# A change to a kernel

A Trainium2 kernel in raw Bass. Each change is traced through the code before it is run; then its result is given, and at the end why.

## The inputs

From the reference program:

~~~python
D_MODEL = 1024
BATCH = 1
SEQ = 512
DEPTH = 1
GRID_W = 64
CTX_LEN = 256
EPS = 1e-6
NA_HEADS = 8
HEAD_DIM = 64
NA_WIDTH = NA_HEADS * HEAD_DIM
NA_ROWS = 8
NA_COLS = 16
ROPE_THETA = 10000.0
SSD_HEADS = 8
SSD_HEAD_DIM = 64
SSD_WIDTH = SSD_HEADS * SSD_HEAD_DIM
SSD_GROUPS = 2
SSD_STATE = 128
SSD_CONV = 3
SSD_CHUNK = 128
GN = SSD_GROUPS * SSD_STATE
XBC_WIDTH = SSD_WIDTH + 2 * GN
MIX_WIDTH = NA_WIDTH + SSD_WIDTH
IN_WIDTH = 3 * NA_WIDTH + SSD_WIDTH + XBC_WIDTH + 2 * SSD_HEADS
D_FF = 2816
FFN_CONV = 3
N_MIXERS = 2
ATT_Q_HEADS = 16
ATT_KV_HEADS = 4
ATT_GROUP = ATT_Q_HEADS // ATT_KV_HEADS
ATT_HEAD_DIM = 64
WINDOW = 128
ATT_BLOCK = 128
REL_BUCKETS = 32
REL_MAX_DIST = 128
RET_HEADS = 4
RET_QK_DIM = D_MODEL // RET_HEADS
RET_V_DIM = 2 * RET_QK_DIM
RET_CHUNK = 128
ROPE_BASE = 10000.0
FFN_HIDDEN = -(-8 * D_MODEL // (3 * 256)) * 256
_drawn_inputs = setup_inputs
def setup_inputs(seed=0):
    out = dict(first_inputs(seed))
    for name, value in second_inputs(seed + 1).items():
        if name != "x":
            out[name + "_2"] = value
    return out
def setup_inputs(seed=0):
    import zlib
    import numpy as np
    out = dict(_drawn_inputs(seed))
    spreads = {}
    factors = {'ctx': 17.372,
     'rpb': 7.085,
     'ssd_conv_b': 8.0,
     'ssd_d': 8.0,
     'ffn_conv_b': 8.0,
     'att_sink_2': 8.0,
     'mix_norm_pre_2': 4.493,
     'mix_norm_post_2': 3.291,
     'ffn_norm_pre_2': 3.019,
     'ffn_norm_post_2': 4.415,
     'c_ctx': 5.075}
    for name, (base, spread) in spreads.items():
        noise = np.random.default_rng([zlib.crc32(name.encode()), seed]).standard_normal(out[name].shape)
        drawn = base * np.exp(spread * noise) if base else spread * noise
        out[name] = __import__('jax').numpy.asarray(drawn.astype(out[name].dtype))
    for name, factor in factors.items():
        out[name] = (out[name] * factor).astype(out[name].dtype)
    return out
~~~

## The kernel

This version passes the check below. Parts that the changes do not touch are left out, as marked.

~~~python
from contextlib import ExitStack
import concourse.bass as bass
import numpy as np
from concourse import mybir
ALU = mybir.AluOpType
ACT = mybir.ActivationFunctionType
F32 = mybir.dt.float32
F32R = mybir.dt.float32r
AX_X = mybir.AxisListType.X
P = 128
D = 1024
DC = D // P
S = 512
CTX = 256
ROWS = 8
EPS = 1e-6
NA_HEADS = 8
# ... lines 18 to 23 left out
NEG = -1e30
BLK = 2048
B_IN, B_OUT, B_UP, B_DOWN = 0, 12, 16, 38
# ... lines 27 to 32 left out
KEY_COL = [0, 8, 24, 32]
VARIANT = [0, 1, 1, 2]
VAR_AT = [16, 8, 0]
WT = 48
PCOL, _at = {}, 0
for _n, _w in [("norm1", 8), ("norm2", 8), ("final", 8), ("mixpre", 8), ("mixpost", 8), ("ffnpre", 8),
               ("ffnpost", 8), ("ssdnorm", 4), ("conv", 32), ("d", 4), ("fconv", 4 * FC), ("adab", 48),
               ("adab2", 48), ("cvec", 16), ("c2", 8), ("sink", 16), ("dtb", 1), ("alog", 1), ("relb", 16)]:
    PCOL[_n] = (_at, _w)
# ... lines 42 to 57 stand in the diff
class Chain:
    def __init__(self, eng, sem):
        self.eng, self.sem, self.n, self.turn = eng, sem, 0, 0
    def __call__(self, ins):
        self.n += 1
        ins.then_inc(self.sem, 1)
        self.eng.wait_ge(self.sem, self.n + self.turn)
    def loop(self, i, per):
        self.turn, self.per, self.at = i * per, per, self.n
    def end(self, turns):
        assert self.n - self.at == self.per, (self.n - self.at, self.per)
        self.n, self.turn = self.at + self.per * turns, 0
def build(nc, T):
    es = ExitStack()
    with es:
        def sb(name, shape, dt=F32):
            return es.enter_context(nc.sbuf_tensor(name, shape, dt))
        def sem(name):
            return es.enter_context(nc.semaphore(name))
        ps = [es.enter_context(nc.psum_tensor(f"bank{i}", [P, 512], F32)) for i in range(8)]
# ... lines 78 to 80 left out
        h_hi = sb("h_hi", [P, DC, S], F32R)
        h_lo = sb("h_lo", [P, DC, S], F32R)
        ada = sb("ada_ring", [P, 2 * BLK])
        arena = sb("arena", [P, ARENA])
# ... lines 85 to 87 left out
        small = sb("small", [P, 1024])
        cdec = sb("chunk_decay", [P, 96])
        ysq_buf = sb("y_squares", [P, S])
        def view(tensor, at, *dims):
            v = tensor[:, at:at + int(np.prod(dims))]
            if len(dims) == 2:
                return v.rearrange("p (a b) -> p a b", b=dims[1])
            if len(dims) == 3:
                return v.rearrange("p (a b c) -> p a b c", b=dims[1], c=dims[2])
            return v
        def view4(tensor, at, a, b, c):
            return tensor[:, at:at + a * b * c].rearrange("p (a b c) -> p a b c", b=b, c=c)
        def A(at, *dims):
            return view(arena, at, *dims)
        def par_(name, rows=P):
            return par[0:rows, PCOL[name][0]:PCOL[name][0] + PCOL[name][1]]
        def con_(name):
            return con[:, CCOL[name][0]:CCOL[name][0] + CCOL[name][1]]
        ident, trif, trib, ones = con_("ident"), con_("trif"), con_("trib"), con_("ones")
# ... lines 107 to 109 left out
        modb = view(small, 64, 32)
        gain2 = view(small, 96, DC)
        mod2 = view(small, 104, 48)
# ... lines 113 to 121 stand in the diff
        wend = view(small, 904, 2, 48)
        par_in, con_in, x_in, ctx_in, wdt_in, x_again, cs_in, con2_in = map(sem, (
            "par_in", "con_in", "x_in", "ctx_in", "wdt_in", "x_again", "cs_in", "con2_in"))
        raw_in = [sem(f"raw_in{s}") for s in range(2)]
        ada_in = [sem(f"ada_in{s}") for s in range(2)]
        row_in = [sem(f"row_in{s}") for s in range(4)]
        hi_done, lo_done = sem("hi_done"), sem("lo_done")
        half_used = sem("half_used")
        tile_free = sem("tile_free")
        z_done = sem("z_done")
        ctx_done, ctx_free = sem("ctx_done"), sem("ctx_free")
        silu_done, ada_used = sem("silu_done"), sem("ada_used")
        row_done, row_out, modt_done, mod_ready = sem("row_done"), sem("row_out"), sem("modt_done"), sem("mod_ready")
        dve_ch = sem("dve_chain")
        sq_done, sq_used, mean_done = sem("sq_done"), sem("sq_used"), sem("mean_done")
        xn_done, aff_done, h_low, hctx_ready = sem("xn_done"), sem("aff_done"), sem("h_low"), sem("hctx_ready")
        tap_done, tap_silu = sem("tap_done"), sem("tap_silu")
        dt_done, dt_act, dt_dve = sem("dt_done"), sem("dt_act"), sem("dt_dve")
        tr_done, tr_even, tr_odd = sem("tr_done"), sem("tr_even"), sem("tr_odd")
        col_done, modb_ready = sem("col_done"), sem("modb_ready")
        brow_done, brow_sb, brow_out, copies_out = sem("brow_done"), sem("brow_sb"), sem("brow_out"), sem("copies_out")
        bias_in, bias2_in = sem("bias_in"), sem("bias2_in")
        down_done, down_free = sem("down_done"), sem("down_free")
# ... lines 145 to 152 stand in the diff
                                           "dmin", "dexp", "e", "bcf", "m", "y", "yf", "yz", "sq", "mean", "root", "yn", "hi", "lo")}
        brow_dram = nc.dram_tensor("bias_rows", (16, 512), F32, kind="Internal").ap()
        copies_dram = nc.dram_tensor("bias_copies", (16, P, 512), F32, kind="Internal").ap()
        block = es.enter_context(nc.Block())
        row_slot = [ada[:, 0:BLK], ada[:, BLK:], A(A_ACC1, BLK), A(A_ACC1 + BLK, BLK)]
# ... lines 158 to 164 stand in the diff
        cosT, sinT, tmp = A(A_COS, S), A(A_SIN, S), A(A_TMP, 4, 512)
# ... lines 166 to 173 stand in the diff
            eng.dma_start(ada[:, s * BLK:(s + 1) * BLK], src).then_inc(ada_in[s], 16)
        def load_block(sp, b, off=0, wait_pe=False):
# ... lines 176 to 186 left out
        def low(pool, b, off=0):
# ... lines 188 to 190 left out
            for q in range(4):
                part = slice(q * 512, q * 512 + 512)
                last = nc.gpsimd.tensor_tensor(w_lo[b % 2][:, part], w_raw[b % 2][:, part], w_hi[b % 2][:, part], ALU.subtract)
            last.then_inc(lo_done, 1)
        def chunk_products(b, ft, bank, k):
            hi, lo = (w[b % 2][:, :].rearrange("p (f k n) -> p f k n", f=2, k=DC) for w in (w_hi, w_lo))
# ... lines 197 to 199 left out
        def products(pe, b, ft, bank, off=0):
# ... lines 201 to 248 left out
        def squares(act, r, c, src, buf, n=S):
# ... lines 250 to 253 left out
        def add_squares(dve, r, c, buf, n=S):
# ... lines 255 to 265 left out
        def mean(pe, r, buf, bank, n=S):
# ... lines 267 to 269 left out
                last = nc.tensor.matmul(ps[bank][:, t:t + 1], s[:, t * P:(t + 1) * P], con_("mean")[:, 0:1], start=True, stop=True)
            last.then_inc(mean_done, 1)
        def root(act, r, bank, n=S):
# ... lines 273 to 277 left out
        def spread(pe, r, bank, n=S, of=None):
# ... lines 279 to 283 left out
        def affine(act, m, gain, shift, xn, hb):
            for c in range(DC):
# ... lines 286 to 291 left out
                nc.scalar.activation(hb[:, c % 2, :], src, ACT.Identity, bias=shift(c),
                                     scale=gain(c)).then_inc(aff_done, 1)
        def normalise(dve, m, src, xn, hb, bank):
            for c in range(DC + 1):
# ... lines 296 to 300 left out
                if c >= 1:
                    dve.wait_ge(aff_done, 8 * m + c)
                    nc.vector.tensor_tensor(h_lo[:, c - 1, :], hb[:, (c - 1) % 2, :], h_hi[:, c - 1, :],
                                            ALU.subtract).then_inc(h_low, 1)
# ... lines 305 to 308 left out
        wdt_ready, hctx_scaled, xr_done, v2_done, v2_free, mod2_ready, wdt_h, vwin_ready = map(sem, (
            "wdt_ready", "hctx_scaled", "xr_done", "v2_done", "v2_free", "mod2_ready", "wdt_h", "vwin_ready"))
        F_OUT, F_UP, F_QKV, F_O, F_UP2 = 20, 28, 72, 84, 92
# ... lines 312 to 318 stand in the diff
        for c in range(2):
            TR.append(([vcT[:, f, c * 128:(c + 1) * 128] for f in range(4)], vctx[:, c, :]))
# ... lines 321 to 323 left out
        for c in range(0, 6, 2):
            src = [(bT, k * 128) if k < 4 else (bcT, (k - 4) * 128) for k in (c, c + 1)]
# ... lines 326 to 454 stand in the diff
        vt2, vtok2 = view(ada, 0, 2, 512), view4(ada, 1024, 4, 4, 128)
        def span2(G):
            g, t = G // 4, G % 4
            lo, hi = max(t - 1, 0), min(t + 1, 3) + 1
# ... lines 459 to 461 left out
        def attention2_pe(pe):
            s = at2
            def scores(G, hq):
                g, t, lo, hi = span2(G)
                u = 4 * G + hq
                if u >= 3:
                    pe.wait_ge(s["probs"], u - 2)
                nc.tensor.matmul(ps[u % 3][:, 0:128 * (hi - lo)], q2[:, 2 * g + hq // 2, t * 128:(t + 1) * 128],
                                 k2[:, g, hq % 2, lo * 128:hi * 128], start=True, stop=True).then_inc(s["scores"], 1)
            def turn(G, hq):
                g, t, lo, hi = span2(G)
                pe.wait_ge(s["norm"], 4 * G + hq + 1)
                if G:
                    pe.wait_ge(*((s["pt_act"], 3 * G - 2 + hq) if hq < 3 else (s["pt_dve"], G)))
                for kb in range(hi - lo):
                    part = slice(kb * 128, (kb + 1) * 128)
                    last = nc.tensor.transpose(ps[3 + hq][:, part], prob2[:, (4 * G + hq) % 8, part], ident)
                last.then_inc(s["ptr"], 1)
            def weigh(G):
                g, t, lo, hi = span2(G)
                pe.wait_ge(s["pt_act"], 3 * G + 3)
                pe.wait_ge(s["pt_dve"], G + 1)
                if G:
                    pe.wait_ge(s["olo"], 2 * G)
                for kb in range(hi - lo):
                    last = nc.tensor.matmul(ps[7][:, :], vtok2[:, lo + kb, g, :], pt2[:, G % 2, kb, :],
                                            start=kb == 0, stop=kb == hi - lo - 1)
                last.then_inc(s["pv"], 1)
# ... lines 490 to 507 left out
            def exp(G, hq):
                g, t, lo, hi = span2(G)
                u = 4 * G + hq
                act.wait_ge(s["nmax"], u + 1)
                if u >= 8:
                    act.wait_ge(s["ptr"], u - 7)
                w = 128 * (hi - lo)
                nc.scalar.activation(prob2[:, u % 8, 0:w], ps[u % 3][:, 0:w], ACT.Exp, scale=-1.0, bias=neg_max[:, u % 16:u % 16 + 1],
                                     accum_out=row_sum[:, u % 16:u % 16 + 1]).then_inc(s["probs"], 1)
            def copy(G, hq):
                g, t, lo, hi = span2(G)
                u = 4 * G + hq
                act.wait_ge(s["ptr"], u + 1)
                if G >= 2:
                    act.wait_ge(s["pv"], G - 1)
                n = hi - lo
                nc.scalar.activation(pt2[:, G % 2, 0:n, hq * 128:(hq + 1) * 128],
                                     ps[3 + hq][:, 0:128 * n].rearrange("p (k q) -> p k q", k=n), ACT.Copy).then_inc(s["pt_act"], 1)
            def out_high(G):
                g, t, lo, hi = span2(G)
                act.wait_ge(s["pv"], G + 1)
                for odd in range(2):
                    nc.scalar.activation(h_hi[64 * odd:64 * odd + 64, 2 * g:2 * g + 2, t * 128:(t + 1) * 128],
                                         heads2(ps[7], odd), ACT.Copy).then_inc(s["ohi"], 1)
# ... lines 532 to 553 left out
            def top(G, hq):
                g, t, lo, hi = span2(G)
                u, w, off = 4 * G + hq, 128 * (hi - lo), (1 - (t - lo)) * 128
                dve.wait_ge(s["scores"], u + 1)
                h = 4 * g + hq
                nc.vector.tensor_tensor_reduce(out=ps[u % 3][:, 0:w], in0=ps[u % 3][:, 0:w], in1=b2[:, h, off:off + w], scale=-1.0,
                                               scalar=neg_sink[:, h:h + 1], op0=ALU.add, op1=ALU.min,
                                               accum_out=neg_max[:, u % 16:u % 16 + 1]).then_inc(s["nmax"], 1)
# ... lines 562 to 566 left out
            def inverse(G):
                four = slice(4 * (G % 4), 4 * (G % 4) + 4)
                dve.wait_ge(s["sinke"], G + 1)
                link(nc.vector.tensor_tensor(row_sum[:, four], row_sum[:, four], sink_e[:, four], ALU.add))
                nc.vector.reciprocal(row_inv[:, four], row_sum[:, four]).then_inc(s["rinv"], 1)
            def out_low(G):
                g, t, lo, hi = span2(G)
                for odd in range(2):
                    dve.wait_ge(s["ohi"], 2 * G + odd + 1)
                    to = (slice(64 * odd, 64 * odd + 64), slice(2 * g, 2 * g + 2), slice(t * 128, (t + 1) * 128))
                    nc.vector.tensor_tensor(h_lo[to], heads2(ps[7], odd), h_hi[to], ALU.subtract).then_inc(s["olo"], 1)
            def copy(G):
                g, t, lo, hi = span2(G)
                u, n = 4 * G + 3, hi - lo
                dve.wait_ge(s["ptr"], u + 1)
                if G >= 2:
                    dve.wait_ge(s["pv"], G - 1)
                nc.vector.tensor_copy(pt2[:, G % 2, 0:n, 384:512],
                                      ps[6][:, 0:128 * n].rearrange("p (k q) -> p k q", k=n)).then_inc(s["pt_dve"], 1)
# ... lines 586 to 601 left out
        def attention2_pool(pool):
            s = at2
            for G in range(NG):
                g, t, lo, hi = span2(G)
# ... lines 606 to 625 left out
            return v.rearrange("p (g e) i -> p g e i", g=2)
        def chunk_of(v, c):
# ... lines 628 to 634 stand in the diff
                if n >= 2:
                    pool.wait_ge(sd["st"], n - 1)
                w = wend[:, d, c * 8:(c + 1) * 8].unsqueeze(2).to_broadcast([P, 8, 64])
# ... lines 638 to 649 left out
            y_gate(pool, 3)
        def y_gate(pool, c):
# ... lines 652 to 658 stand in the diff
                if n >= 2:
                    pe.wait_ge(sd["stf"], n - 1)
# ... lines 661 to 664 left out
            def sums(c):
# ... lines 666 to 671 left out
                for d in range(2):
# ... lines 673 to 675 left out
                    for h in range(HEADS):
                        col = dtok[:, c, 16 + 8 * d + h:17 + 8 * d + h]
# ... lines 678 to 697 left out
                    last = nc.tensor.matmul(ps[7][:, c:c + 1], y_sq[:, f, :], con_("mean512")[:, 0:1], start=f == 0, stop=f == 3)
# ... lines 699 to 814 left out
        def _(sp):
            sp.dma_start(par[:], T["par"]).then_inc(par_in, 16)
            for k in range(8):
# ... lines 818 to 820 left out
                if k == 1:
                    sp.dma_start(con[:], T["con"]).then_inc(con_in, 16)
                    sp.dma_start(wdt[:], T["wdt"]).then_inc(wdt_in, 16)
                if k == 3:
                    sp.dma_start(X, T["x"].rearrange("p (c n) -> p c n", c=DC)).then_inc(x_in, 16)
                if k == 6:
                    load_block(sp, 0)
            sp.dma_start(HC, T["ctx"].rearrange("p (c n) -> p c n", c=DC)).then_inc(ctx_in, 16)
            load_block(sp, 1)
            load_ada(sp, T["ada1"][8], 8)
# ... lines 831 to 837 stand in the diff
            sp.dma_start(brow_dram, brow).then_inc(brow_out, 16)
            for b in range(4, 14):
                load_block(sp, b, wait_pe=b - 2 < 7)
# ... lines 841 to 865 stand in the diff
                for u in range(2):
                    load_block(sp, B_UP + u, 2 * i)
                    load_ada(sp, T["ada2"][bass.ds(u + 2 * i, 1)].rearrange("a p n -> p (a n)"), 24 + u, 2 * i)
# ... lines 869 to 888 left out
            for c in range(DC):
                sp.wait_ge(out_odd if c % 2 else out_ready, c // 2 + 1)
                sp.dma_start(T["out"][:, c, :], XR[:, c, :]).then_inc(out_done, 16)
            sp.wait_ge(out_done, 16 * DC)
        @block.gpsimd
        def _(pool):
            def lows(b0, blocks):
                with pool.Fori(0, blocks // 2) as i:
                    low(pool, b0, 2 * i)
# ... lines 898 to 904 stand in the diff
                pool.wait_ge(sqf_done, f + 1)
                if f == 0:
                    nc.gpsimd.tensor_copy(SQF[:, 2, :], SQF[:, 0, :]).then_inc(sqf_used, 1)
                else:
                    pool.wait_ge(sqf_used, f)
                    nc.gpsimd.tensor_tensor(SQF[:, 2, :], SQF[:, 2, :], SQF[:, f % 2, :], ALU.add).then_inc(sqf_used, 1)
            nc.gpsimd.memset(A(A2_K, 4096), 0.0).then_inc(at2["zero"], 1)
# ... lines 912 to 924 left out
        def _(pe):
# ... lines 926 to 986 left out
            for k, (srcs, _) in enumerate(TR):
                if k == TR_DT:
# ... lines 989 to 997 left out
                    nc.tensor.matmul(ps[6][:, 96:192], ones, dtok[:, :, 16:32], start=True, stop=True).then_inc(sd["cs"], 1)
# ... lines 999 to 1004 left out
                last.then_inc(tr_done, 1)
            pe.wait_ge(tr_even, (N_TR + 1) // 2)
            pe.wait_ge(tr_odd, N_TR // 2)
# ... lines 1008 to 1014 stand in the diff
                    for n in range(4):
                        pe.wait_ge(tile_free, f0 + n - 3 + 4 * i)
# ... lines 1017 to 1061 left out
                nc.tensor.matmul(ps[4][:, 4 + t:5 + t], SQF[:, 2, t * P:(t + 1) * P], con_("mean")[:, 0:1], start=True, stop=True)
# ... lines 1063 to 1085 left out
                    last = nc.tensor.matmul(ps[5][:, t:t + 1], SQ2[:, f % 2, t * P:(t + 1) * P], con_("mean")[:, 0:1],
                                            start=f == 0 and t == 0, stop=f == DC - 1 and t == 3)
# ... lines 1088 to 1099 left out
        def _(act):
# ... lines 1101 to 1127 left out
            for n, (kind, j) in enumerate(KINDS):
                if 5 <= n < 19:
                    load_ada(act, T["ada1"][n + 5], n + 5)
                if kind in ("xs", "b", "c"):
# ... lines 1132 to 1135 left out
                    for dst, src, buf, made, summed in todo:
# ... lines 1137 to 1140 left out
                        nc.scalar.activation(buf, src, ACT.Identity, bias=conv[:, 3, m:m + 1],
                                             scale=conv[:, 1, m:m + 1]).then_inc(tap_done, 1)
# ... lines 1143 to 1154 left out
                if kind == "z":
                    act.wait_ge(half_used, n + 1)
                    if j == 0:
                        act.wait_ge(brow_out, 16)
# ... lines 1159 to 1161 left out
            for k in range(0, N_TR, 2):
                act.wait_ge(tr_done, k + 1)
                nc.scalar.activation(TR[k][1], ps[k % 4][:, 0:512], ACT.Copy).then_inc(tr_even, 1)
# ... lines 1165 to 1171 stand in the diff
                    for u in range(2):
                        act.wait_ge(tile_free, f0 + 2 * u - 2 + 4 * i)
                        act.wait_ge(half_used, 2 * b0 + 2 * u + 1 + 4 * i)
                        if taps0 is not None:
                            j = 2 * i + u
                            nc.scalar.activation(HB2[:, u, :], ps[2 * u][:, :], ACT.Identity, bias=fconv[:, 3, bass.ds(j, 1)],
                                                 scale=fconv[:, 1, bass.ds(j, 1)]).then_inc(tap_done, 1)
                            act.wait_ge(tile_free, f0 + 2 * u + 1 + 4 * i)
# ... lines 1180 to 1245 left out
        def _(dve):
# ... lines 1247 to 1296 left out
            for c in range(DC):
                dve.wait_ge(aff_done, c + 1)
                nc.vector.tensor_tensor(h_lo[:, c, :], HB1[:, c % 2, :], h_hi[:, c, :], ALU.subtract).then_inc(h_low, 1)
            dve.wait_ge(con2_in, 16)
            dve.wait_ge(cs_in, 16)
            def rope(src, dst, scale):
                nc.vector.scalar_tensor_tensor(out=tmp[:, 0, :], in0=src[:, :], scalar=scale, in1=cosT, op0=ALU.mult, op1=ALU.mult)
                for q in range(4):
                    to, of = slice(32 * q, 32 * q + 32), slice(32 * (q ^ 1), 32 * (q ^ 1) + 32)
# ... lines 1306 to 1316 stand in the diff
                    break
                bank, cbank = ps[n % 4], ps[4 + n % 2][:, 0:CTX]
                if n:
# ... lines 1320 to 1329 stand in the diff
                    m = {"xs": 0, "b": 4, "c": 6}[kind] + j
                    taps += 1
# ... lines 1332 to 1371 left out
            for k in range(1, N_TR, 2):
# ... lines 1373 to 1382 left out
                dve.wait_ge(tr_done, k + 1)
# ... lines 1384 to 1389 left out
                w = wend[:, d, :].rearrange("p (c h) -> p c h", c=6)
                last = nc.vector.tensor_tensor(w, w, dtok[:, :, 8 * d:8 * d + 8], ALU.mult)
# ... lines 1392 to 1398 stand in the diff
                dve.wait_ge(half_used, 2 * B_OUT + n + 1)
                nc.vector.scalar_tensor_tensor(out=XR[:, n, :], in0=ps[n % 4][:, :], scalar=modb[:, n:n + 1], in1=XR[:, n, :],
                                               op0=ALU.mult, op1=ALU.add).then_inc(tile_free, 1)
# ... lines 1402 to 1417 left out
            def hidden_low(g0, t, off=0):
                dve.wait_ge(g_hi, g0 + t + 1 + off)
                part = slice(2 * (t % 2), 2 * (t % 2) + 2)
# ... lines 1421 to 1521 left out
def constants():
    i = np.arange(P)
    f32 = np.float32
# ... lines 1525 to 1531 stand in the diff
        qc = 16 * t + np.arange(16)
        start = np.clip(qc - NA_COLS // 2, 0, 64 - NA_COLS)
        kc = KEY_COL[t] + np.arange(32)
        inside = (kc[None] >= start[:, None]) & (kc[None] < start[:, None] + NA_COLS)
        mask[:, VARIANT[t]] = np.where(np.tile(inside, (8, 1)), 0.0, NEG).astype(f32)[:, None, :]
# ... lines 1537 to 1543 left out
    con2 = np.zeros((32, 1024), f32)
# ... lines 1545 to 1547 left out
def kernel(**inputs):
# ... lines 1549 to 1574 left out
    p = {
# ... lines 1576 to 1585 left out
        "dtb": a["dt_bias"][0].reshape(16, 1), "alog": a["a_log"][0].reshape(16, 1), "relb": a["rel_bias_2"],
    }
    par = np.zeros((P, NPAR), f32)
# ... lines 1589 to 1596 stand in the diff
        "x": a["x"][0].T.reshape(DC, P, S).transpose(1, 0, 2).reshape(P, DC * S),
# ... lines 1598 to 1604 stand in the diff
    r = run_bass_kernel_spmd(nc, [arrays], core_ids=[0])
    out = r.results[0]["out_dram"]
    return np.ascontiguousarray(out.transpose(1, 0, 2).reshape(D, S).T)[None]
~~~

## The check

Each version is built for the chip and then run in the instruction-level simulator with its race detector on. The run must end, and the outputs must be finite and agree with the reference within bounds. A version can fail by a data race, a semaphore race, a deadlock, NaN or inf, wrong values, a read of memory that it has not written, or a refusal by the build. The simulator fills memory that was never written with NaN and refuses most reads of bytes that still belong to an earlier tile.

## Change 1, to the kernel above

~~~diff
--- before.py
+++ after.py
@@ -42,16 +42,16 @@
     _at += _w
 NPAR = _at
 CCOL, _at = {}, 0
-for _n, _w in [("ident", 128), ("trif", 128), ("trib", 128), ("ones", 128), ("mean", 128), ("mean512", 128), ("flip", 128), ("flip16", 128), ("eps", 1)]:
+for _n, _w in [("ident", 128), ("trif", 128), ("trib", 128), ("ones", 128), ("mean", 128), ("mean512", 128), ("eps", 1)]:
     CCOL[_n] = (_at, _w)
     _at += _w
 NCON = _at
-ARENA = 25088
+ARENA = 28672
 A_HCTX, A_ACC1, A_VT, A_VCT, A_XSCT, A_BCT = 0, 2048, 6144, 8192, 9216, 10240
 A_KT, A_KCT, A_X, A_XST, A_BT, A_CT, A_COS, A_SIN, A_TMP = 10752, 12800, 13824, 17920, 19968, 20992, 22016, 22528, 23040
-A_QT, A_ZT = 13824, 15872
+A_QT, A_ZT, A_CON2 = 13824, 25088, 15872
 A_VCTX, A_VKEY, A_DTROW, A_XTOK, A_BTOK = 0, 2048, 22016, 6144, 22016
-A_QST, A_KST, A_PROB, A_PT, A_OTOK = 1024, 1536, 9216, 23552, 24576
+A_VWIN, A_PROB, A_PT = 1024, [9216, 9728, 10240, 1024], [23552, 27136]
 A_HIN, A_XW, A_STATE, A_XDT, A_CS, A_CB, A_E = 2048, 0, 1024, 0, 10240, 14336, 22016
 A_XR, A_HID, A_ACC2, A_T, A_SQ = 0, 4096, 15360, 21504, 23552
 A2_Q, A2_K, A2_BIAS, A2_PROB, A2_PT, A2_Y = 4096, 8192, 12288, 18432, 21504, 4096
@@ -113,9 +113,8 @@
         silu_c2, gain3, gain4 = view(small, 152, DC), view(small, 160, DC), view(small, 168, DC)
         post1, post2 = view(small, 176, DC), view(small, 184, DC)
         neg_max, row_sum, row_inv, sink_e = (view(small, 192 + 16 * k, 16) for k in range(4))
-        kcst = view(small, 256, CTX)
         neg_a = small[0:16, 512:513]
-        neg_sink, sink_in = view(small, 192 + 64, 16), view(small, 192 + 80, 16)
+        neg_sink, sink_in, ctx_top = view(small, 256, 16), view(small, 272, 16), view(small, 288, 16)
         dtok = view(small, 520, 6, 32)
         cscol = view(small, 712, 2, 48)
         tmp48 = view(small, 808, 2, 48)
@@ -145,8 +144,7 @@
         g_hi, g_split = sem("g_hi"), sem("g_split")
         out_ready, out_done = sem("out_ready"), sem("out_done")
         yn_done, xr_odd, out_odd = sem("yn_done"), sem("xr_odd"), sem("out_odd")
-        names = ("staged", "scores", "nmax", "probs", "ptr", "ptout", "outs", "ofree", "otr", "ohi", "olo")
-        at1 = {n: sem(f"att1_{n}") for n in names}
+        at1 = {n: sem(f"att1_{n}") for n in ("zero", "scores", "top", "nmax", "probs", "rinv", "norm", "ptr", "pt", "pv", "ohi", "olo")}
         at2 = {n: sem(f"att2_{n}") for n in ("zero", "scores", "nmax", "probs", "sinkin", "sinke", "rinv", "norm",
                                               "ptr", "pt_act", "pt_dve", "pv", "ohi", "olo")}
         sd = {n: sem(f"ssd_{n}") for n in ("tr", "tok", "cs", "col", "wend", "xw", "st", "stf", "cb", "cbf", "bc",
@@ -158,7 +156,7 @@
         X, XR, HC = A(A_X, DC, S), A(A_XR, DC, S), A(A_HCTX, DC, CTX)
         acc1, acc2 = A(A_ACC1, 4096), A(A_ACC2, 6144)
         HID, YN = A(A_HID, FC, S), A(A2_Y, DC, S)
-        qT, kT, kcT, vT, vcT = A(A_QT, 4, S), A(A_KT, 4, S), A(A_KCT, 4, CTX), A(A_VT, 4, S), A(A_VCT, 4, CTX)
+        q1, kT, kcT, vT, vcT = view4(arena, A_QT, 4, 2, S), A(A_KT, 4, S), A(A_KCT, 4, CTX), A(A_VT, 4, S), A(A_VCT, 4, CTX)
         xsT, xscT, bT, bcT, cT, zT = (A(A_XST, 4, S), A(A_XSCT, 4, CTX), A(A_BT, 2, S), A(A_BCT, 2, CTX),
                                       A(A_CT, 2, S), A(A_ZT, 4, S))
         vkey, vctx, xtok, btok = A(A_VKEY, 8, 512), A(A_VCTX, 2, 512), A(A_XTOK, 6, 512), A(A_BTOK, 6, 256)
@@ -166,8 +164,8 @@
         mask = ada[:, 3072:3840].rearrange("p (v r c) -> p v r c", v=3, r=8)
         bias_w = ada[:, 0:3072].rearrange("p (r h c) -> p r h c", h=NA_HEADS, r=8)
         dtrow = [arena[0:16, A_DTROW + 768 * k:A_DTROW + 768 * (k + 1)] for k in range(4)]
-        onehot, negrow, brow = (arena[0:32, A_ZT:A_ZT + 512], arena[0:16, A_ZT + 512:A_ZT + 1024],
-                                arena[0:16, A_ZT + 1024:A_ZT + 1536])
+        onehot, negrow, brow = (arena[0:32, A_CON2:A_CON2 + 512], arena[0:16, A_CON2 + 512:A_CON2 + 1024],
+                                arena[0:16, A_CON2 + 1024:A_CON2 + 1536])
         def load_ada(eng, src, c, off=0):
             eng.wait_ge(ada_used, c - 1 + off)
             s = c % 2
@@ -312,7 +310,7 @@
         def tokens(v, c0, w):
             return v.rearrange("p (r c) -> p r c", r=ROWS)[:, :, c0:c0 + w]
         TR = []
-        vwin = A(A_QST, 2, 4, 128)
+        vwin = A(A_VWIN, 2, 4, 128)
         for t in range(4):
             for half in range(2):
                 TR.append(([vwin[:, half, f, :] for f in range(4)], vkey[:, 2 * t + half, :]))
@@ -326,129 +324,118 @@
             TR.append(([v[:, f, at:at + 128] for v, at in src for f in range(2)],
                        btok[:, c:c + 2, :].rearrange("p a b -> p (a b)")))
         N_TR, TR_DT = len(TR), 11
-        def unit1(u):
-            hh, t = u // 4, u % 4
-            pp = slice(64 * hh, 64 * hh + 64)
-            q = A(A_QST, 512)[pp, t * 128:(t + 1) * 128]
-            prods = [((0, 256), q, tokens(A(A_KST, 512)[pp], KEY_COL[t], 32)), ((256, 512), q, kcst[pp])]
-            return dict(hh=hh, t=t, prods=prods, n=4, width=512, flip=con_("flip16"))
-        def v1(u, kb, i):
-            col = bass.ds(i * 128 + 64 * (u // 4), 64)
-            return vkey[:, 2 * (u % 4) + kb, col] if kb < 2 else vctx[:, kb - 2, col]
-        def place1(buf, i, pair):
-            dst = buf[:, bass.ds(i, 1), :].rearrange("p a (r t c) -> p (a t) r c", r=ROWS, t=4)
-            return dst, ps[7][:, :].rearrange("p (t r c) -> p t r c", t=4, r=ROWS)
-        def bias1(u, i):
-            at = VAR_AT[VARIANT[u % 4]]
-            return bias_w[:, :, bass.ds(i * 2 + u // 4, 1), at:at + 32].rearrange("p r a c -> p (r a) c")
-        ATT1 = dict(s=at1, U=8, unit=unit1, v=v1, place=place1, bias=bias1, staged=48,
-                    prob=A(A_PROB, 3, 512), pt=A(A_PT, 2, 512), otok=A(A_OTOK, 4, 128))
-        LOOPS = 4
-        def attention_pe(pe, a):
-            s, U = a["s"], a["U"]
-            with pe.Fori(0, LOOPS) as i:
-                def scores(u):
-                    if u == 0:
-                        pe.wait_ge(s["staged"], (i + 1) * a["staged"])
-                    if u >= 3:
-                        pe.wait_ge(s["probs"], i * U + u - 2)
-                    for m, ((c0, c1), q, k) in enumerate(a["unit"](u)["prods"]):
-                        if m == 0:
-                            nc.tensor.matmul(ps[u % 3][:, c0:c1], a["unit"](u)["flip"], a["bias"](u, i), start=True, stop=False)
-                        last = nc.tensor.matmul(ps[u % 3][:, c0:c1], q, k, start=m > 0, stop=True)
-                    last.then_inc(s["scores"], 1)
-                def turn(u):
-                    pe.wait_ge(s["probs"], i * U + u + 1)
-                    if u >= 2:
-                        pe.wait_ge(s["ptout"], i * U + u - 1)
-                    for kb in range(a["unit"](u)["n"]):
-                        part = slice(kb * 128, (kb + 1) * 128)
-                        last = nc.tensor.transpose(ps[3 + u % 2][:, part], a["prob"][:, u % 3, part], ident)
-                    last.then_inc(s["ptr"], 1)
-                def weigh(u):
-                    n = a["unit"](u)["n"]
-                    pe.wait_ge(s["ptout"], i * U + u + 1)
-                    if u % 4 == 0 and u >= 8:
-                        pe.wait_ge(s["ofree"], i * (U // 4) + u // 4 - 1)
-                    for kb in range(n):
-                        last = nc.tensor.matmul(ps[5 + u // 4 % 2][:, 64 * (u % 4):64 * (u % 4) + 64],
-                                                a["pt"][:, u % 2, kb * 128:(kb + 1) * 128],
-                                                a["v"](u, kb, i), start=kb == 0, stop=kb == n - 1)
-                    last.then_inc(s["outs"], 1)
-                def back(pair):
-                    pe.wait_ge(s["ofree"], i * (U // 4) + 2 * pair + 2)
-                    for t in range(4):
-                        last = nc.tensor.transpose(ps[7][:, t * 128:(t + 1) * 128], a["otok"][:, t, :], ident)
-                    last.then_inc(s["otr"], 1)
-                for u in range(U + 4):
-                    if u < U:
-                        scores(u)
-                    if 2 <= u < U + 2:
-                        turn(u - 2)
-                    if 3 <= u < U + 3:
-                        weigh(u - 3)
-                    if u >= 8 and u < U + 3 and (u - 4) % 8 == 0:
-                        back((u - 4) // 8 - 1)
-                    if u == U + 3:
-                        back(U // 8 - 1)
-        def attention_act(act, a):
-            s, U, NP = a["s"], a["U"], a["U"] // 8
-            with act.Fori(0, LOOPS) as i:
-                def probs(u):
-                    w = a["unit"](u)["width"]
-                    act.wait_ge(s["nmax"], i * U + u + 1)
-                    if u >= 3:
-                        act.wait_ge(s["ptr"], i * U + u - 2)
-                    nc.scalar.activation(a["prob"][:, u % 3, 0:w], ps[u % 3][:, 0:w], ACT.Exp,
-                                         bias=neg_max[:, u:u + 1], accum_out=row_sum[:, u:u + 1]).then_inc(s["probs"], 1)
-                def out(u):
-                    w = a["unit"](u)["width"]
-                    act.wait_ge(s["ptr"], i * U + u + 1)
-                    if u >= 2:
-                        act.wait_ge(s["outs"], i * U + u - 1)
-                    nc.scalar.activation(a["pt"][:, u % 2, 0:w], ps[3 + u % 2][:, 0:w], ACT.Copy).then_inc(s["ptout"], 1)
-                for u in range(U + 4):
-                    if 2 <= u < U + 2:
-                        out(u - 2)
-                    if u < U:
-                        probs(u)
-                    if u >= 4 and (u - 4) % 8 == 7:
-                        pair = (u - 4) // 8
-                        act.wait_ge(s["otr"], i * NP + pair + 1)
-                        dst, src = a["place"](h_hi, i, pair)
-                        nc.scalar.activation(dst, src, ACT.Copy).then_inc(s["ohi"], 1)
-        def attention_dve(dve, link, a):
-            s, U, NP = a["s"], a["U"], a["U"] // 8
-            with dve.Fori(0, LOOPS) as i:
-                link.loop(i, U + U // 4)
-                def top(u):
-                    w = a["unit"](u)["width"]
-                    dve.wait_ge(s["scores"], i * U + u + 1)
-                    out = ps[u % 3][:, 0:256].rearrange("p (r c) -> p r c", r=ROWS)
-                    link(nc.vector.tensor_tensor(out, out, mask[:, VARIANT[u % 4]], ALU.add))
-                    nc.vector.tensor_reduce(neg_max[:, u:u + 1], ps[u % 3][:, 0:w], AX_X, ALU.max,
-                                            negate=True).then_inc(s["nmax"], 1)
-                def free(h):
-                    four = slice(4 * h, 4 * h + 4)
-                    dve.wait_ge(s["probs"], i * U + 4 * h + 4)
-                    link(nc.vector.reciprocal(row_inv[:, four], row_sum[:, four]))
-                    dve.wait_ge(s["outs"], i * U + 4 * h + 4)
-                    nc.vector.tensor_tensor(a["otok"][:, :, 64 * (h % 2):64 * (h % 2) + 64],
-                                            ps[5 + h % 2][:, 0:256].rearrange("p (t n) -> p t n", t=4),
-                                            row_inv[:, four].unsqueeze(2).to_broadcast([P, 4, 64]), ALU.mult)\
-                        .then_inc(s["ofree"], 1)
-                for u in range(U + 4):
-                    if u < U:
-                        top(u)
-                    if u >= 4 and u % 4 == 3:
-                        free((u - 4) // 4)
-                        if (u - 4) % 8 == 7:
-                            pair = (u - 4) // 8
-                            dve.wait_ge(s["ohi"], i * NP + pair + 1)
-                            dst, src = a["place"](h_lo, i, pair)
-                            nc.vector.tensor_tensor(dst, src, a["place"](h_hi, i, pair)[0], ALU.subtract)\
-                                .then_inc(s["olo"], 1)
-                link.end(LOOPS)
+        NG = 16
+        prob1, pt1 = [A(at, 512) for at in A_PROB], [A(at, 4, 256) for at in A_PT]
+        def attention1_pe(pe):
+            s = at1
+            def scores(G, odd):
+                j, t, u = G // 4, G % 4, 2 * G + odd
+                if u >= 3:
+                    pe.wait_ge(s["probs"], u - 2)
+                q = q1[:, j, odd, t * 128:(t + 1) * 128]
+                nc.tensor.matmul(ps[u % 3][:, 0:256], q, tokens(kT[:, j, :], KEY_COL[t], 32), start=True, stop=True)
+                nc.tensor.matmul(ps[u % 3][:, 256:512], q, kcT[:, j, :], start=True, stop=True).then_inc(s["scores"], 1)
+            def turn(G, odd):
+                u = 2 * G + odd
+                pe.wait_ge(s["norm"], u + 1)
+                if u >= 4:
+                    pe.wait_ge(s["pt"], u - 3)
+                for kb in range(4):
+                    part = slice(kb * 128, (kb + 1) * 128)
+                    last = nc.tensor.transpose(ps[3 + u % 4][:, part], prob1[u % 4][:, part], ident)
+                last.then_inc(s["ptr"], 1)
+            def weigh(G):
+                j, t = G // 4, G % 4
+                pe.wait_ge(s["pt"], 2 * G + 2)
+                if G >= 2:
+                    pe.wait_ge(s["olo"], 2 * G - 2)
+                pair = slice(j * 128, (j + 1) * 128)
+                for kb in range(4):
+                    v = vkey[:, 2 * t + kb, pair] if kb < 2 else vctx[:, kb - 2, pair]
+                    last = nc.tensor.matmul(ps[7][:, 256 * (G % 2):256 * (G % 2) + 256], v, pt1[G % 2][:, kb, :],
+                                            start=kb == 0, stop=kb == 3)
+                last.then_inc(s["pv"], 1)
+            for G in range(NG + 2):
+                if G < NG:
+                    scores(G, 0)
+                    scores(G, 1)
+                if G >= 2:
+                    weigh(G - 2)
+                if 1 <= G <= NG:
+                    turn(G - 1, 0)
+                    turn(G - 1, 1)
+        def out1(G, odd):
+            j, t = G // 4, G % 4
+            rows, at = slice(64 * odd, 64 * odd + 64), 256 * (G % 2) + 128 * odd
+            hi, lo = (h[rows, j:j + 1, :].rearrange("p a (r t c) -> p (a t) r c", r=ROWS, t=4)[:, t] for h in (h_hi, h_lo))
+            return hi, lo, ps[7][rows, at:at + 128].rearrange("p (r c) -> p r c", r=ROWS)
+        def attention1_act(act):
+            s = at1
+            def exp(G, odd):
+                u = 2 * G + odd
+                act.wait_ge(s["nmax"], u + 1)
+                if u >= 4:
+                    act.wait_ge(s["ptr"], u - 3)
+                nc.scalar.activation(prob1[u % 4], ps[u % 3][:, :], ACT.Exp, scale=-1.0, bias=neg_max[:, u % 16:u % 16 + 1],
+                                     accum_out=row_sum[:, u % 16:u % 16 + 1]).then_inc(s["probs"], 1)
+            def copy(G, odd):
+                u = 2 * G + odd
+                act.wait_ge(s["ptr"], u + 1)
+                if G >= 2:
+                    act.wait_ge(s["pv"], G - 1)
+                nc.scalar.activation(pt1[G % 2][:, :, 128 * odd:128 * odd + 128],
+                                     ps[3 + u % 4][:, :].rearrange("p (k q) -> p k q", k=4), ACT.Copy).then_inc(s["pt"], 1)
+            def out_high(G):
+                act.wait_ge(s["pv"], G + 1)
+                for odd in range(2):
+                    hi, lo, src = out1(G, odd)
+                    nc.scalar.activation(hi, src, ACT.Copy).then_inc(s["ohi"], 1)
+            for G in range(NG + 2):
+                if G < NG:
+                    exp(G, 0)
+                if G >= 2:
+                    out_high(G - 2)
+                if G < NG:
+                    exp(G, 1)
+                if 1 <= G <= NG:
+                    copy(G - 1, 0)
+                    copy(G - 1, 1)
+        def attention1_dve(dve):
+            s = at1
+            def top(G, odd):
+                j, t, u = G // 4, G % 4, 2 * G + odd
+                local = ps[u % 3][:, 0:256].rearrange("p (r c) -> p r c", r=ROWS)
+                at, col = VAR_AT[VARIANT[t]], slice(u % 16, u % 16 + 1)
+                dve.wait_ge(s["scores"], u + 1)
+                nc.vector.tensor_tensor(local, local, mask[:, VARIANT[t]], ALU.add).then_inc(s["top"], 1)
+                nc.vector.tensor_reduce(ctx_top[:, col], ps[u % 3][:, 256:512], AX_X, ALU.min).then_inc(s["top"], 1)
+                dve.wait_ge(s["top"], 2 * u + 2)
+                nc.vector.tensor_tensor_reduce(out=local, in0=local, in1=bias_w[:, :, 2 * j + odd, at:at + 32], scale=-1.0,
+                                               scalar=ctx_top[:, col], op0=ALU.add, op1=ALU.min,
+                                               accum_out=neg_max[:, col]).then_inc(s["nmax"], 1)
+            def inverse(G):
+                two = slice(2 * G % 16, 2 * G % 16 + 2)
+                dve.wait_ge(s["probs"], 2 * G + 2)
+                nc.vector.reciprocal(row_inv[:, two], row_sum[:, two]).then_inc(s["rinv"], 1)
+            def out_low(G):
+                for odd in range(2):
+                    dve.wait_ge(s["ohi"], 2 * G + odd + 1)
+                    hi, lo, src = out1(G, odd)
+                    nc.vector.tensor_tensor(lo, src, hi, ALU.subtract).then_inc(s["olo"], 1)
+            for G in range(NG + 2):
+                if 1 <= G <= NG:
+                    inverse(G - 1)
+                if G < NG:
+                    top(G, 0)
+                    top(G, 1)
+                if G >= 2:
+                    out_low(G - 2)
+        def attention1_pool(pool):
+            s = at1
+            for u in range(2 * NG):
+                pool.wait_ge(s["rinv"], u // 2 + 1)
+                nc.gpsimd.tensor_scalar(prob1[u % 4], prob1[u % 4], row_inv[:, u % 16:u % 16 + 1], 1.0,
+                                        ALU.mult, ALU.mult).then_inc(s["norm"], 1)
         NG = 16
         q2, k2, b2 = A(A2_Q, 8, 512), view4(arena, A2_K, 4, 2, 512), A(A2_BIAS, QH, 384)
         prob2, pt2 = A(A2_PROB, 8, 384), view4(arena, A2_PT, 2, 3, 512)
@@ -628,7 +615,7 @@
             return v[:, :, c * 128:(c + 1) * 128]
         def ssd_pool():
             pool = nc.gpsimd
-            pool.wait_ge(at1["outs"], 32)
+            pool.wait_ge(at1["pv"], NG)
             pool.wait_ge(sd["wend"], 3)
             for n in range(10):
                 d, c = n % 2, ORDER[n % 2][n // 2]
@@ -652,7 +639,7 @@
             pool.wait_ge(sd["yf"], c + 1)
             nc.gpsimd.tensor_tensor(chunk_of(xsT, c), chunk_of(xsT, c), chunk_of(zT, c), ALU.mult).then_inc(sd["yz"], 1)
         def ssd_pe(pe):
-            pe.wait_ge(at1["olo"], 4)
+            pe.wait_ge(at1["olo"], 2 * NG)
             for n in range(10):
                 d, k = n % 2, n // 2
                 pe.wait_ge(sd["xw"], n + 1)
@@ -831,7 +818,7 @@
             load_ada(sp, T["ada1"][9], 9)
             sp.dma_start(arena[:, A_COS:A_COS + 1024], T["cs"]).then_inc(cs_in, 16)
             sp.wait_ge(h_low, 8)
-            sp.dma_start(arena[0:32, A_ZT:A_ZT + 1024], T["con2"]).then_inc(con2_in, 16)
+            sp.dma_start(arena[0:32, A_CON2:A_CON2 + 1024], T["con2"]).then_inc(con2_in, 16)
             load_block(sp, 2, wait_pe=True)
             load_block(sp, 3, wait_pe=True)
             sp.wait_ge(brow_sb, 1)
@@ -841,25 +828,12 @@
             for b in (14, 15):
                 load_block(sp, b)
             sp.wait_ge(ada_used, 24)
-            rp = T["rpb"]
             for r in range(ROWS):
-                src = bass.AP(tensor=rp.tensor, offset=64 + (7 - r) * NA_HEADS * 31 - 16,
-                              ap=[[1, 16], [31, 8 * NA_HEADS], [1, WT]])
-                sp.dma_start(ada[16 * r:16 * r + 16, 0:3072].rearrange("p (a c) -> p a c", c=WT), src).then_inc(bias_in, 16)
+                sp.dma_start(ada[16 * r:16 * r + 16, 0:3072], T["rpb"][:, (7 - r) * NA_HEADS * WT:(15 - r) * NA_HEADS * WT]).then_inc(bias_in, 16)
             sp.dma_start(ada[:, 3072:3840], T["mask"]).then_inc(bias_in, 16)
-            sp.wait_ge(tile_free, 20)
-            sp.wait_ge(ctx_free, 14)
-            sp.wait_ge(tr_done, 8)
-            def stage_pair(i):
-                for dst, src in ((A(A_QST, 512), qT), (A(A_KST, 512), kT), (kcst, kcT)):
-                    sp.dma_start(dst, src[:, bass.ds(i, 1), :].rearrange("p a n -> p (a n)")).then_inc(at1["staged"], 16)
-            stage_pair(0)
             src = bass.AP(tensor=brow_dram.tensor, offset=0, ap=[[512, QH], [0, P], [1, 512]])
             sp.wait_ge(brow_out, 16)
             sp.dma_start(copies_dram, src).then_inc(copies_out, 16)
-            with sp.Fori(0, LOOPS - 1) as i:
-                sp.wait_ge(at1["scores"], (i + 1) * 8)
-                stage_pair(i + 1)
             sp.wait_ge(sd["y"], 4)
             sp.dma_start(XR, T["x"].rearrange("p (c n) -> p c n", c=DC)).then_inc(x_again, 16)
             with sp.Fori(0, 11) as i:
@@ -898,7 +872,11 @@
                     low(pool, b0 + 1, 2 * i)
             low(pool, 0)
             low(pool, 1)
-            lows(2, B_OUT)
+            lows(2, 2)
+            pool.wait_ge(brow_out, 16)
+            nc.gpsimd.memset(A(A_QT, 4096), 0.0).then_inc(at1["zero"], 1)
+            lows(4, B_OUT - 2)
+            attention1_pool(pool)
             ssd_pool()
             lows(B_OUT + 2, 36)
             for f in range(DC):
@@ -1008,7 +986,7 @@
             pe.wait_ge(sd["wend"], 3)
             pe.wait_ge(modb_ready, 1)
             pe.wait_ge(bias_in, 16 * 9)
-            attention_pe(pe, ATT1)
+            attention1_pe(pe)
             ssd_pe(pe)
             def tiles(b0, f0, turns):
                 with pe.Fori(0, turns) as i:
@@ -1165,7 +1143,7 @@
             act.wait_ge(sd["col"], 1)
             nc.scalar.activation(wend, tmp48, ACT.Exp).then_inc(sd["wend"], 1)
             nc.scalar.activation(cdec[:, :], ps[6][:, 96:192], ACT.Exp).then_inc(sd["wend"], 1)
-            attention_act(act, ATT1)
+            attention1_act(act)
             ssd_act(act)
             def glu(b0, f0, taps0, silu0):
                 with act.Fori(0, 11) as i:
@@ -1306,11 +1284,14 @@
                     last = nc.vector.scalar_tensor_tensor(out=tmp[to, 1, :], in0=src[of, :], scalar=scale, in1=sinT[to],
                                                           op0=ALU.mult, op1=ALU.mult)
                 link(last)
-                one, two = tmp[:, 0, :], tmp[:, 1, :]
-                if scale != 1.0:
-                    dst = dst.rearrange("p (t r c) -> p r t c", t=4, r=ROWS)
-                    one, two = (v.rearrange("p (r t c) -> p r t c", r=ROWS, t=4) for v in (one, two))
-                nc.vector.tensor_tensor(dst, one, two, ALU.add).then_inc(tile_free, 1)
+                if scale == 1.0:
+                    nc.vector.tensor_tensor(dst, tmp[:, 0, :], tmp[:, 1, :], ALU.add).then_inc(tile_free, 1)
+                    return
+                for odd in range(2):
+                    rows = slice(64 * odd, 64 * odd + 64)
+                    one, two = (tmp[rows, k, :].rearrange("p (r t c) -> p r t c", r=ROWS, t=4) for k in range(2))
+                    last = nc.vector.tensor_tensor(dst[rows, odd, :].rearrange("p (t r c) -> p r t c", t=4, r=ROWS), one, two, ALU.add)
+                last.then_inc(tile_free, 1)
             taps = 0
             for n, (kind, j) in enumerate(KINDS):
                 if kind == "z":
@@ -1320,10 +1301,17 @@
                     dve.wait_ge(tile_free, n)
                 if n < N_CTX and kind in "kv":
                     dve.wait_ge(ctx_done, n + 1)
-                    nc.vector.tensor_copy({"k": kcT, "v": vcT}[kind][:, j, :], cbank).then_inc(ctx_free, 1)
+                    if kind == "k":
+                        nc.vector.tensor_scalar(kcT[:, j, :], cbank, -1.0, None, ALU.mult).then_inc(ctx_free, 1)
+                    else:
+                        nc.vector.tensor_copy(vcT[:, j, :], cbank).then_inc(ctx_free, 1)
                 dve.wait_ge(half_used, n + 1)
-                if kind in "kq":
-                    rope(bank, {"k": kT, "q": qT}[kind][:, j, :], 0.125 if kind == "q" else 1.0)
+                if kind == "k":
+                    rope(bank, kT[:, j, :], 1.0)
+                elif kind == "q":
+                    if j == 0:
+                        dve.wait_ge(at1["zero"], 1)
+                    rope(bank, q1[:, j], 0.125)
                 elif kind == "v":
                     nc.vector.tensor_copy(vT[:, j, :], bank[:, :]).then_inc(tile_free, 1)
                 else:
@@ -1392,7 +1380,7 @@
             last.then_inc(sd["wend"], 1)
             dve.wait_ge(sd["wend"], 3)
             dve.wait_ge(bias_in, 16 * 9)
-            attention_dve(dve, link, ATT1)
+            attention1_dve(dve)
             ssd_dve(dve, link)
             dve.wait_ge(x_again, 16)
             for n in range(8):
@@ -1525,7 +1513,6 @@
     trif = (i[:, None] <= i[None, :]).astype(f32)
     con = np.concatenate([np.eye(P, dtype=f32), trif, np.ascontiguousarray(trif.T), np.ones((P, P), f32),
                           np.full((P, P), 1.0 / D, f32), np.full((P, P), 1.0 / 512, f32),
-                          np.eye(P, dtype=f32)[::-1], np.kron(np.eye(8, dtype=f32), np.eye(16, dtype=f32)[::-1]),
                           np.full((P, 1), EPS, f32)], axis=1)
     mask = np.zeros((P, 3, 8, 32), f32)
     for t in range(4):
@@ -1589,8 +1576,10 @@
     for name, v in p.items():
         at, n = PCOL[name]
         par[:v.shape[0], at:at + n] = v
-    rpb = np.zeros(64 + 8 * 465 + 64, f32)
-    rpb[64:64 + 8 * 465] = a["rpb"][0].transpose(1, 0, 2).reshape(-1)
+    rows = np.zeros((16, 15, NA_HEADS, WT), f32)
+    for q in range(16):
+        rows[q, :, :, q + 1:q + 32] = a["rpb"][0].transpose(1, 0, 2)
+    rpb = rows.reshape(16, 15 * NA_HEADS * WT)
     con, mask, cs, con2 = constants()
     arrays = {
         "w": w, "wdt": wdt, "ada1": ada1, "ada2": ada2, "par": par, "rpb": rpb, "con": con, "mask": mask, "cs": cs, "con2": con2,
@@ -1598,7 +1587,7 @@
         "ctx": a["ctx"][0].T.reshape(DC, P, CTX).transpose(1, 0, 2).reshape(P, DC * CTX),
     }
     arrays = {f"{k}_dram": np.ascontiguousarray(v) for k, v in arrays.items()}
-    nc = bacc.Bacc("TRN2", target_bir_lowering=False, num_devices=1)
+    nc = bacc.Bacc("TRN2", target_bir_lowering=False, num_devices=1, dynamic_dma_scratch_size=2048)
     T = {k[:-5]: nc.dram_tensor(k, v.shape, mybir.dt.from_np(v.dtype), kind="ExternalInput").ap() for k, v in arrays.items()}
     T["out"] = nc.dram_tensor("out_dram", (P, DC, S), F32, kind="ExternalOutput").ap()
     build(nc, T)
~~~

### Trace

1. Hunks in diff order.
- Constants: `flip` and `flip16` leave `con` (-256 columns); ARENA 25088 to 28672; new A_ZT, A_CON2, A_VWIN, A_PROB, A_PT.
- `small`: `kcst` goes, `ctx_top` takes 288..303. `at1` gets new semaphore names.
- `qT` becomes `q1` [4,2,512]; the con2 views move to A_CON2; `vwin`'s offset is renamed A_VWIN.
- Attention 1 rewritten: scores in banks 0-2, transposes in 3-6, output in bank 7; GpSimd normalises.
- SSD start waits: `pv` 16, `olo` 32.
- SP: con2 destination, plain bias DMAs, staging removed.
- Pool: split `lows`, memset, `attention1_pool`.
- PE, ACT and DVE call sites; `rope` writes two halves; `kcT` is negated.
- Host: flip constants, padded `rpb`, `dynamic_dma_scratch_size=2048`.

2. Arena map. q1 13824..17920; zT 25088..27136; pt1 23552..24576 and 27136..28160; prob1 at 9216, 9728, 10240 and 1024, 512 each. vctx is 0..1024, vkey 2048..6144, xtok 6144..9216, btok 22016..23552, kT 10752..12800, kcT 12800..13824. No live pair overlaps: vwin, xscT, bcT and dtrow are dead after the transposes, and PE waits `tr_even`, `tr_odd` and `wend` 3 before attention. Space: arena +14336 bytes per partition, con -1024; the scratch drops from 16384 to 2048 if counted in bytes, -14336. Net does not grow.

3. q1 initial contents. Who writes the zero halves? `memset(A(A_QT, 4096), 0.0)` covers all of q1, after `brow_out` 16. That follows SP's `h_low` 8, so X is consumed, and the con2 rows and brow have been read. DVE waits `at1["zero"]` before the first q. PE reaches both writers through DVE's `wend` increment. Closed.

4. Can Pool's new wait starve PE? Pool does blocks 0..3, then waits for `brow_out`; SP already sits at `brow_sb` before loading block 4, so nothing before brow can need block 4. `lows(2, 2)` covers 2,3 and `lows(4, 10)` covers 4..13, the same set as the old `lows(2, 12)`. No cycle.

5. Values. In `rope`, rows 0-63 go to half 0 and rows 64-127 to half 1, reordered (t r c). With the other rows zero, a 128-row product gives one head. Context scores use negated kcT, so they are -s; local becomes `-(s+mask+bias)` by scale=-1.0, and `neg_max` is the min of both. `Exp(scale=-1.0, bias=neg_max)` gives exp(s-max) in both halves. Bias: the old read, flipped, had column c-q-1; `rows[q, :, :, q + 1:q + 32]` gives c-q-1. Row shift 7-r, 8 rows x 8 heads x 48 = 3072. Agreement.

6. Score ring. u=0,1,2 free; u=3 waits `probs` 1, so exp(0) has left bank 0; u=17 waits 15; u=31 waits 29. `top` waits 2u+2 on its own two increments before the fused reduce. `neg_max` column u%16 is rewritten only after exp(u-3). `row_sum`: exp(u) waits `ptr` u-3, behind turn(u-4), behind the norm and hence inverse for u-4. `row_inv` at u-16 is likewise read long before. Closed.

7. prob1 and pt1. exp(4) waits `ptr` 1, so slot 0 was transposed. Pool waits `rinv` u//2+1, and inverse waited `probs` 2G+2. turn(4) waits `pt` 1 for bank 3; u=31 waits 28. copy(2) waits `pv` 1, so pt1[0] was used. Deadlock check at g=2: scores(4), scores(5) need probs 2 and 3; weigh(0) needs `pt` 2 from ACT's trip 1; turn(1) needs `norm` 4 from inverse(1). At g=17, weigh(15) needs `pt` 32 from ACT's trip 16. No cycle.

8. Bank 7. weigh(G) writes `ps[7][:, 256 * (G % 2):256 * (G % 2) + 256]`, all 128 partitions, and waits `olo` 2G-2, meaning out_low(G-2) finished. Is the other half of the same bank still being read for G-1? Take G=3: PE waits `olo` 4 (G=0,1) and `pt` 8. For ACT: out_high(2) is issued in trip 4, before copy(3,1) in trip 4; ScalarE is strict FIFO, so `pt` 8 stands behind it. The ACT side is plausibly ordered.

9. DVE side at G=3. DVE trip 4 runs inverse(3), top(4,0), top(4,1), out_low(2). PE trip 5 runs scores(10) (probs 8), scores(11) (probs 9), weigh(3). `probs` 9 is exp(8), needing `nmax` 9, top(4,0). `pt` 8 goes back through `norm` 8 and `rinv` 4 to inverse(3), the start of DVE trip 4. None reaches out_low(2), which comes after top(4,1). So out_low(2), reading bank 7 columns 0..255 in rows 0-63 then 64-127, and weigh(3), writing columns 256..511 of all rows, have no order. The columns are disjoint, but the Trainium skill's PSUM page says to guard by bank and quadrant, not address: a TensorE write against a VectorE read there collides even at disjoint columns.

10. Does the first overlap exist earlier? G=1 has no `olo` wait at all: weigh(1) in PE trip 3 waits `pt` 4, while out_low(0) in DVE trip 2 follows top(2,1); PE holds only `probs` 5 (exp(4), top(2,0)). Unordered. Last: weigh(15) in trip 17 issues no scores, waits `olo` 28, and out_low(14) in DVE trip 16 follows inverse(15); unordered too. ACT's out_high(G) against DVE's out_low(G-1) is a read-read pair in that bank, without an order either. The old code used separate banks 5 and 6 with `ofree`.

11. SSD start. `pv` 16 implies all transposes and weighs finished, so Pool may overwrite vctx with xw; `olo` 32 frees bank 7 and h_lo for PE. The `zT` view moved under the same name.

12. Weighing. Values, slots and progress hold. The remaining exposure is bank 7: TensorE writes one half while VectorE may read the other half in the same quadrants, with no semaphore path between them, from G=1 on. Byte-exact race checking would let it through; bank-level checking should flag it. The forecast is a PSUM bank conflict, with a pass remaining possible.

Verdict before the run: it fails with a data race (chance of passing: 42 in 100).

### Result

The version failed with a data race.

~~~text
PsumBankConflict: PSUM bank conflict (core 0): PE WRITE(bank7) and the earlier DVE READ(bank7) both use PSUM bank 7, partitions 0-31, and nothing orders them: the earlier instruction is DVE instruction #233 and engine PE is only synchronized with DVE instructions through #232.
Prior Instruction I-6387 : DVE TensorTensor wait:S[att1_ohi]>=1 out=[dt.float32r@h_lo_set:[[4096, 64], [64, 8], [1, 16]]] in=[dt.float32@bank7_set:[[512, 64], [1, 128]], dt.float32r@h_hi_set:[[4096, 64], [64, 8], [1, 16]]] op=AluOpType.subtract  update:S[att1_olo]++1
Current Instruction I-1610 :  PE Matmult wait:S[att1_pt]>=4 out=[dt.float32@bank7_set+256:[[512, 128], [1, 256]]] in=[dt.float32@arena_set+27136:[[28672, 128], [1, 256]], dt.float32@arena_set+3072:[[28672, 128], [1, 128]]] start_tensor_calc=True stop_tensor_calc=False tile_size=(128, 128) tile_position=(0, 0) 
~~~

## Trying a fix

Steps 9 and 10 found it: PE's matmul waiting `att1_pt` 4 is weigh(1), and DVE #233 is out_low(0) with `att1_ohi` 1. PE is synchronized only through #232, so bank 7 is shared unordered. `weigh` has to wait for out_low(G-1).

~~~diff
--- before.py
+++ after.py
@@ -348,6 +348,6 @@
                 j, t = G // 4, G % 4
                 pe.wait_ge(s["pt"], 2 * G + 2)
-                if G >= 2:
-                    pe.wait_ge(s["olo"], 2 * G - 2)
+                if G:
+                    pe.wait_ge(s["olo"], 2 * G)
                 pair = slice(j * 128, (j + 1) * 128)
                 for kb in range(4):
~~~

`olo` 2G counts both halves of out_low(G-1), so weigh(G) follows every read of bank 7. out_high(G) waits `pv` G+1, which now also orders ACT's read behind DVE's earlier one. PE trip G+2 needs out_low(G-1) of DVE trip G+1, whose needs lie in PE trips up to G+1, so no cycle appears. A later fault in the new values or in the left-out SSD lines could still show. Chance of passing: 82 in 100.

The patched version passed the check.

The run confirms that the bank 7 conflict is gone and that the new wait brings no deadlock; the patched version was not run on a chip. The patch cures the fault. It gives up the overlap of `weigh(G)` with `out_low(G-1)`, so the two column halves no longer buy any. Attention 2's `weigh` already waits for `olo` at `2 * G`, and the printed code shows no other place to mend.

## Why change 1 failed

PSUM is guarded by bank and 32-partition quadrant, not by column. Before the change, the products went to banks 5 and 6. The `ofree` wait in `weigh` never ran with `U=8`, but `back` waited for both banks' reads before the next loop turn wrote them again.

A run on a chip would be harmed whenever the two accesses overlap in time: the Trainium skill's PSUM page says such a pair raises `PSUM_COLLISION` and mostly corrupts the read.

The trace in hindsight. The forecast was right. Steps 8 to 10 decided it, and step 10 named the very pair reported. Two statements there are false. The first is "PE holds only `probs` 5 (exp(4), top(2,0))". PE also waits for `pt` 4, and on ScalarE `copy(1, 1)` stands behind `exp(2, 1)`, which needs `nmax` 6 from `top(2, 1)`. Step 9 leaves out the same path for `pt` 8, which reaches `top(4, 1)`; its conclusion stands.

The second is that `out_high(G)` and `out_low(G-1)` are "without an order either". For G from 1 to 13 they were ordered before the patch: on ScalarE `out_high(G)` stands behind `exp(G + 2, 0)`, which waits for `top(G + 2, 0)`, and that follows `out_low(G-1)` on VectorE. Only G=14 and G=15, where no `exp` comes first in the trip, lacked an order. So the fix's sentence that `pv` G+1 "now also orders" these reads brings something new for those two only: there `out_high(G)` waits for `weigh(G)`, which in the patched version waits for `out_low(G-1)`. The passing run shows no failure from the doubts closed on layout, values and progress. Step 4's "nothing before brow can need block 4" rested partly on left-out lines.

To carry over. When a change splits one PSUM bank into two column halves for double buffering, check that any two accesses by different engines to a quadrant of that bank are ordered, whichever halves they touch and even if both are reads, since the guard goes by bank and quadrant, not by column.
